# A change to a kernel

A Trainium2 kernel in Tile. Each change is traced through the code before it is run; then its result is given, and at the end why.

## The inputs

From the reference program:

~~~python
D_MODEL = 1024
BATCH = 1
SEQ = 2048
DEPTH = 1
CHUNK = 64
CONV_A_GROUPS = 8
CONV_A_GROUP_DIM = D_MODEL // 16
CONV_A_DIM = CONV_A_GROUPS * CONV_A_GROUP_DIM
CONV_A_WIDTH = 3
DN_HEADS = 4
DN_HEAD_DIM = D_MODEL // 8
DN_DIM = DN_HEADS * DN_HEAD_DIM
DN_CONV_WIDTH = 4
MIX_DIM = CONV_A_DIM + DN_DIM
IN_PROJ_DIM = 3 * CONV_A_DIM + 4 * DN_DIM + 2 * DN_HEADS
N_GROUPS = 4
EXPERTS_PER_GROUP = 8
N_EXPERTS = N_GROUPS * EXPERTS_PER_GROUP
TOP_K = 2
EXPERT_FF = D_MODEL // 2
MOE_BLOCK = 128
EPS = 1e-6
kernel_name = "hybrid_conv_deltanet_hmoe_block"
_drawn_inputs = setup_inputs
def setup_inputs(seed: int = 0) -> dict:
    key = jax.random.key(seed)
    ks = jax.random.split(key, 18)
    f32 = jnp.float32
    def normal(k, shape, scale):
        return jax.random.normal(k, shape, f32) * scale
    def gain(k, shape):
        return 1.0 + 0.05 * jax.random.normal(k, shape, f32)
    dt = jnp.exp(jax.random.uniform(ks[7], (DEPTH, DN_HEADS), f32, math.log(1e-3), math.log(1e-1)))
    return {
        "x": normal(ks[0], (BATCH, SEQ, D_MODEL), 1.0),
        "mix_norm_g": gain(ks[1], (DEPTH, D_MODEL)),
        "w_in": normal(ks[2], (DEPTH, D_MODEL, IN_PROJ_DIM), D_MODEL ** -0.5),
        "conv_a_w": normal(ks[3], (DEPTH, CONV_A_WIDTH, CONV_A_DIM), CONV_A_WIDTH ** -0.5),
        "conv_a_norm_g": gain(ks[4], (DEPTH, CONV_A_DIM)),
        "dn_conv_w": normal(ks[5], (DEPTH, DN_CONV_WIDTH, 3 * DN_DIM), DN_CONV_WIDTH ** -0.5),
        "dn_a_log": jnp.log(jax.random.uniform(ks[6], (DEPTH, DN_HEADS), f32, 1.0, 16.0)),
        "dn_dt_bias": dt + jnp.log(-jnp.expm1(-dt)),
        "dn_norm_g": gain(ks[8], (DEPTH, DN_HEAD_DIM)),
        "w_out": normal(ks[9], (DEPTH, MIX_DIM, D_MODEL), MIX_DIM ** -0.5),
        "ffn_norm_g": gain(ks[10], (DEPTH, D_MODEL)),
        "router_group_w": normal(ks[11], (DEPTH, D_MODEL, N_GROUPS), D_MODEL ** -0.5),
        "router_expert_w": normal(ks[12], (DEPTH, D_MODEL, N_EXPERTS), D_MODEL ** -0.5),
        "w_gate": normal(ks[13], (DEPTH, N_EXPERTS, D_MODEL, EXPERT_FF), D_MODEL ** -0.5),
        "w_up": normal(ks[14], (DEPTH, N_EXPERTS, D_MODEL, EXPERT_FF), D_MODEL ** -0.5),
        "w_down": normal(ks[15], (DEPTH, N_EXPERTS, EXPERT_FF, D_MODEL), EXPERT_FF ** -0.5),
        "final_norm_g": gain(ks[16], (D_MODEL,)),
    }
def setup_inputs(seed=0):
    import zlib
    import numpy as np
    out = dict(_drawn_inputs(seed))
    spreads = {}
    factors = {}
    for name, (base, spread) in spreads.items():
        noise = np.random.default_rng([zlib.crc32(name.encode()), seed]).standard_normal(out[name].shape)
        drawn = base * np.exp(spread * noise) if base else spread * noise
        out[name] = __import__('jax').numpy.asarray(drawn.astype(out[name].dtype))
    for name, factor in factors.items():
        out[name] = (out[name] * factor).astype(out[name].dtype)
    return out
~~~

## The kernel

This version passes the check below. Parts that the changes do not touch are left out, as marked.

~~~python
from contextlib import ExitStack, nullcontext
import concourse.bass as bass
import concourse.tile as tile
from concourse import mybir
from concourse.bass import ds
from concourse._compat import with_exitstack
F32 = mybir.dt.float32
F16 = mybir.dt.float16
BF16 = mybir.dt.bfloat16
I32 = mybir.dt.int32
AF = mybir.ActivationFunctionType
OP = mybir.AluOpType
# ... lines 13 to 15 left out
P = 128
S = 2048
D = 1024
KT = D // P
NT = S // P
NB = 4
TB = S // NB
CB = TB // P
H = 4
EPS = 1e-6
WS = 64.0
NE = 32
FF = 512
def bc(ap, shape):
    return ap.to_broadcast(shape)
@with_exitstack
def hybrid_block(ctx, tc, x, mix_g, w_in, ca_w, ca_g, dn_w, a_log, dt_bias, dn_g, w_out,
# ... lines 33 to 35 left out
    V, A, G, T = nc.vector, nc.scalar, nc.gpsimd, nc.tensor
    consts = ctx.enter_context(tc.tile_pool(name="consts", bufs=1))
    dram = ctx.enter_context(tc.tile_pool(name="dram", bufs=1, space=DRAM))
# ... lines 39 to 44 left out
    V.tensor_scalar(id32, jmp, 0.0, None, op0=OP.is_equal)
    id16 = consts.tile([P, P], F16, name="id16")
    G.tensor_scalar(id16, jmp, 0.0, None, op0=OP.is_equal)
    eps = consts.tile([P, 1], F32, name="eps")
    V.memset(eps, EPS)
    eps2 = consts.tile([P, 1], F32, name="eps2")
    V.memset(eps2, P * EPS * EPS)
    pcol = consts.tile([P, 73], F32, name="pcol")
    gw = consts.tile([P, KT], F32, name="gw")
    ydr = dram.tile([2, KT, P, S], F16, name="ydr")
# ... lines 55 to 71 left out
    def split(hi, lo, src, scale, eng=None):
        A.activation(hi, src, AF.Copy, scale=scale)
        (eng or V).scalar_tensor_tensor(lo, src, scale, hi, op0=OP.mult, op1=OP.subtract)
    def rsqrt(dst, src, scale, add=eps):
        A.activation(dst, src, AF.Ln, bias=add, scale=scale)
        A.activation(dst, dst, AF.Exp, scale=-0.5)
    with ExitStack() as ph1:
        cp = ph1.enter_context(tc.tile_pool(name="cp", bufs=1))
        hTp = ph1.enter_context(tc.tile_pool(name="hTp", bufs=1))
        wstp = ph1.enter_context(tc.tile_pool(name="wstp", bufs=2))
        whlp = ph1.enter_context(tc.tile_pool(name="whlp", bufs=6))
        accp = ph1.enter_context(tc.tile_pool(name="accp", bufs=2, space=PSUM))
        ahalo = cp.tile([P, 2], F32, name="ahalo")
        hT = [hTp.tile([P, 2, KT, TB], F16, name=f"hT{b}") for b in range(NB)]
        w_in_v = w_in[0].rearrange("(k p) c -> p k c", p=P)
        wbs = cp.tile([P, KT, 8], F32, name="wbs")
        wba = cp.tile([P, KT, 2, 8], F16, name="wba")
# ... lines 89 to 95 left out
        def halve_w(st):
            w = whlp.tile([P, 2, KT, P], F16, name="whl")
            split(w[:, 0], w[:, 1], st, WS)
# ... lines 99 to 109 left out
        def slices(g, n):
            for _ in range(n):
# ... lines 112 to 114 left out
        def merge(main, others):
# ... lines 116 to 125 left out
            for g in [main] + [o[0] for o in others]:
                for _ in g or ():
                    pass
        dn = ph1.enter_context(ExitStack())
        if True:
            one = dn.enter_context(tc.tile_pool(name="one", bufs=1))
            lng = dn.enter_context(tc.tile_pool(name="lng", bufs=2))
            two = dn.enter_context(tc.tile_pool(name="two", bufs=2))
            dp = dn.enter_context(tc.tile_pool(name="dp", bufs=3, space=PSUM))
            rp = dn.enter_context(tc.tile_pool(name="rp", bufs=2, space=PSUM))
            op = dn.enter_context(tc.tile_pool(name="op", bufs=1, space=PSUM))
            gmix = one.tile([P, D], F32, name="gmix")
            nc.scalar.dma_start(gmix, mix_g[0:1, :].to_broadcast([P, D]))
# ... lines 139 to 142 left out
            def load_x(b, c):
                pool, tag = ((two, "cv"), (two, "cv"), (two, "raw"), (two, "raw"))[c] if b == 0 else (wstp, "wst")
                xt = pool.tile([P, D], F32, name="xt", tag=tag)
                nc.sync.dma_start(xt, x2[b * TB + c * P:b * TB + (c + 1) * P, :])
                return xt
            def prep(b, xs=None):
                ss = two.tile([P, CB], F32, name="ss")
                for c in range(CB):
                    xt = xs[c] if xs else load_x(b, c)
                    pool, tag = (whlp, "whl") if b else (lng, "kq")
                    hh = pool.tile([P, 2, D], F16, name="hh", tag=tag)
                    A.activation(hh[:, 0], xt, AF.Square, accum_out=ss[:, c:c + 1])
                    (G if b > 1 or b and c % 2 else V).tensor_tensor(xt, xt, gmix, op=OP.mult)
                    rsqrt(ss[:, c:c + 1], ss[:, c:c + 1], 1.0 / D)
                    split(hh[:, 0], hh[:, 1], xt, ss[:, c:c + 1])
                    if b and PSPL:
                        yield 1
                    for i in range(2):
                        pt = dp.tile([P, KT, P], F16, name="d")
                        for k in range(KT):
                            pin(T.transpose(pt[:, k, :], hh[:, i, k * P:(k + 1) * P], id16), b and PPIN)
                        (A.copy if b>1 and i else V.tensor_copy)(hT[b][:, i, :, c * P:(c + 1) * P], pt)
                    yield 1
            gates = {}
            def gate_cols(b):
                pb = dp.tile([P, CB, 2, 8], F32, name="d")
                for c in range(CB):
                    cs = slice(c * P, (c + 1) * P)
# ... lines 171 to 174 left out
                A.activation(t8, pb[:, :, 1, :], AF.Copy, scale=1.0 / WS)
# ... lines 176 to 181 left out
                A.activation(nbeta, nbeta, AF.Exp, scale=-1.0)
# ... lines 183 to 186 left out
                V.tensor_tensor(z[:, 0], ba[:, :, 4:8], bc(dtb[:, None, :], [P, CB, H]), op=OP.add)
                V.tensor_scalar(z[:, 1], z[:, 0], -1.0, None, op0=OP.mult)
                V.tensor_tensor(z[:, 1], z[:, 0], z[:, 1], op=OP.max)
                A.activation(z[:, 1], z[:, 1], AF.Exp, scale=-1.0)
# ... lines 191 to 198 left out
                V.scalar_tensor_tensor(z[:, 0], z[:, 0], -1.0, bc(ea[:, None, :], [P, CB, H]), op0=OP.mult, op1=OP.mult)
# ... lines 200 to 212 left out
                pt = dp.tile([48, P], BF16, name="d")
                pin(T.transpose(pt, g3.rearrange("p a b -> p (a b)"), idb), b and GPIN)
                gr = cp.tile([48, P], BF16, name=f"grow{b}")
                V.tensor_copy(gr, pt)
                gates[b] = (beta, nbeta, nG, eG, gr)
            dscr = dram.tile([H, NB, 2, CB, 8, 16, 16], F32, name="dscr")
            state = {}
            rawprev = {}
            def stage1(h, b, ws, X):
# ... lines 222 to 226 left out
                for i in range(3):
                    acc = X["acc"][i] if i < len(X.get("acc", ())) else (yield from project(ws[i], b))
                    A.activation(raw[:, i, 3:], acc, AF.Copy, scale=1.0 / WS)
# ... lines 230 to 234 left out
                A.activation(zr, acc, AF.Copy, scale=1.0 / WS)
# ... lines 236 to 247 left out
                A.activation(sg[:, :, 0:3], cv, AF.Exp, scale=-1.0)
                A.activation(sg[:, :, 3], zc, AF.Exp, scale=-1.0)
                V.tensor_scalar(sg, sg, 1e18, None, op0=OP.min)
                A.activation(sg, sg, AF.Ln, bias=1.0)
                A.activation(sg, sg, AF.Exp, scale=-1.0)
# ... lines 253 to 257 left out
            def stage2(h, b, X):
# ... lines 259 to 262 left out
                A.activation(q2, qT, AF.Square, scale=P * EPS ** 0.5)
# ... lines 264 to 268 left out
                for c in range(CB):
                    A.activation(junk, pk[:, c], AF.Square, accum_out=kn[:, 0, c:c + 1])
                A.activation(kn[:, 0], kn[:, 0], AF.Ln, bias=eps)
                A.activation(kn[:, 1], kn[:, 0], AF.Exp, scale=-0.5)
                A.activation(kn[:, 2], kn[:, 0], AF.Exp, scale=0.5)
# ... lines 274 to 278 left out
                for c in range(CB):
                    u = c * H + h
                    T.matmul(pG[:, c], bc(sel[:, u:u + 1], [48, P]), grow, start=(c == 0), stop=False,
                             skip_group_check=True)
                eG = one.tile([P, CB, P], F32, name="eG")
                A.activation(eG, pG, AF.Exp)
                T.matmul(pG, idb, bc(mneg[:, None, :], [P, CB, P]), start=False, stop=True, skip_group_check=True)
# ... lines 286 to 291 left out
                G.tensor_tensor(kq, cv[:, :, 0:2], bc(eG[:, :, None, :], [P, CB, 2, P]), op=OP.mult)
                kd = lng.tile([P, CB, P], F32, name="kd")
                V.tensor_tensor(kd, pk, bc(DT[:, :, P - 1:P], [P, CB, P]), op=OP.mult)
# ... lines 295 to 313 left out
                pt = dp.tile([P, CB, P], F32, name="d")
                for c in range(CB):
                    T.transpose(pt[:, c], cv[:, c, 2, :], id32)
                vt = lng.tile([P, CB, P], F32, name="vt")
                V.tensor_tensor(vt, pt, bc(kn[:, 2, :, None], [P, CB, P]), op=OP.mult)
# ... lines 319 to 322 left out
                for i in range(1, 16):
                    q = pr[:, 0:i * i].rearrange("p (m j) -> p m j", m=i)
                    V.tensor_tensor(q, Ts[:, 0:i, 0:i].rearrange("p j m -> p m j"),
                                    bc(fs[:, None, 0:i, i], [32, i, i]), op=OP.mult)
# ... lines 327 to 335 left out
            def stage3(h, b, X):
                q2, eL, kq, kd, E, it, vt, d2, kn, zr = (X[n] for n in ("q2", "eL", "kq", "kd", "E", "it", "vt", "d2",
                                                                       "kn", "zr"))
                for _ in range(S3D):
                    yield 1
                Tm = one.tile([P, CB, P], F32, name="Tm")
                V.tensor_tensor(Tm.rearrange("p c (k m) -> p c k m", m=16),
                                bc(d2[:, :, None, :], [P, CB, 8, 16]), bc(bd[:, None, :, None], [P, CB, 8, 16]),
# ... lines 344 to 351 left out
                V.tensor_tensor(Yz.rearrange("p c (g q w) -> p c g q w", q=2, w=16)[:, :, :, 0],
                                py.rearrange("p c (g w) -> p c g w", w=16),
                                bc(part(lmask, 0)[:, None], [P, CB, 4, 16]), op=OP.mult)
# ... lines 355 to 363 left out
                lo, up = (slice(0, 32), slice(64, 96)), (slice(32, 64), slice(96, 128))
# ... lines 365 to 378 left out
                pt = dp.tile([h2, CB, h2], F32, name="d")
                for c in range(CB):
                    T.transpose(pt[:, c], U[0:h2, c, 0:h2], id32[0:h2, 0:h2])
                V.tensor_copy(Tm[0:h2, :, 0:h2], pt)
# ... lines 383 to 394 left out
                for c in range(CB):
# ... lines 396 to 409 left out
                    if not (b == NB - 1 and c == CB - 1):
# ... lines 411 to 424 left out
                A.activation(osq, po, AF.Square)
# ... lines 426 to 433 left out
            def store_y(m, b, y, pool):
                yh = pool.tile([P, 2, TB], F16, name="yh")
                split(yh[:, 0], yh[:, 1], y, 1.0)
# ... lines 437 to 439 left out
            for h in range(H):
                for b in range(NB):
# ... lines 442 to 452 left out
            def conv_a(m, b, ws):
                acc = yield from project(ws[0], b)
                cs = at("acs", [P, TB])
                A.activation(cs, acc, AF.Copy, scale=1.0 / WS)
# ... lines 457 to 472 left out
                A.activation(osq, cv, AF.Square)
# ... lines 474 to 485 left out
            def main2():
                for m in range(4):
                    nxt = load_ws(wcache.setdefault(H + m + 1, []), cols_a(m + 1) if m < 3 else ())
                    for b in range(NB):
# ... lines 490 to 507 left out
            acc0 = [accp.tile([P, TB], F32, name="acc") for _ in range(2)]
            p0 = prep(0, xs)
            ws = wcache[0] = []
            def tile0(c):
                cs = slice(c * P, (c + 1) * P)
# ... lines 513 to 533 left out
            split(wba[:, :, 0, :], wba[:, :, 1, :], wbs, WS)
# ... lines 535 to 544 left out
            pi, ji, sh = (mtmp[:, q].bitcast(I32) for q in (0, 1, slice(2, 4)))
# ... lines 546 to 556 left out
            V.scalar_tensor_tensor(pf[:, 2, :], pf[:, 1, :], 1.0, pf[:, 0, :], op0=OP.add, op1=OP.is_equal)
# ... lines 558 to 563 left out
            V.tensor_tensor(bd, pf[:, 0, 0:8], pf[:, 1, :].rearrange("p (b i) -> p b i", i=16)[:, :, 0], op=OP.is_equal)
            blocks(6)
            bones = cp.tile([P, P], F32, name="bones")
            V.tensor_tensor(bones, pf[:, 0, :], pf[:, 1, :], op=OP.is_equal)
# ... lines 568 to 585 left out
            for i in range(len(units) + 2):
# ... lines 587 to 591 left out
                if i < NB:
                    others.append((gate_cols(i) if i else gt0, GTN, GTP))
                if i + 1 < NB:
                    others.append((prep(i + 1), PREP[i], PRP))
                if i < len(units) and i % NB == NB - 1:
                    h = i // NB + 1
                    cols = [1536 + 512 * q + P * h for q in range(4)] if h < H else cols_a(0)
                    others.append((load_ws(wcache.setdefault(h, []), cols), len(cols)))
                if i < len(units):
                    merge(main1(i), others)
                else:
                    merge(slices(rest, 32), others)
            dn.close()
            o1 = ctx.enter_context(tc.tile_pool(name="o1", bufs=2, side="right", reuse_waits="tile"))
            o2 = ctx.enter_context(tc.tile_pool(name="o2", bufs=2, side="right", reuse_waits="tile"))
            opj = ctx.enter_context(ExitStack())
            wop = opj.enter_context(tc.tile_pool(name="wop", bufs=1, side="right", reuse_waits="tile"))
            yp = opj.enter_context(tc.tile_pool(name="yp", bufs=2, side="right", reuse_waits="tile"))
            ap = ph1.enter_context(tc.tile_pool(name="ap", bufs=1, reuse_waits="tile"))
            app = ph1.enter_context(tc.tile_pool(name="app", bufs=2, space=PSUM, reuse_waits="tile"))
            where.update({n: (ap, n) for n in ("au", "acv", "osq", "yh")}, pn=(app, "pn"), acs=(ap, "acs2"))
            wo = wop.tile([P, 2, KT, D], F16, name="wo")
            w_out_v = w_out[0].rearrange("(k p) c -> p k c", p=P)
            def load_wo():
                for k in range(KT):
                    st = wstp.tile([P, D], F32, name="wst")
                    nc.sync.dma_start(st, w_out_v[:, k, :])
                    split(wo[:, 0, k], wo[:, 1, k], st, WS)
                    yield 1
            merge(slices(rest, 48), [(load_wo(), KT)])
            for _ in rest:
                pass
    if "y" in dbg:
        nc.sync.dma_start(dbg["y"], ydr)
    if dbg.get("stop") == "y":
        return
    IO = bass.IndirectOffsetOnAxis
    SYNC = mybir.DependencyInfo(mybir.DependencyClass.Sync, mybir.DependencyReason.DATA)
# ... lines 630 to 637 stand in the diff
    acc_d = dram.tile([S, D], F32, name="acc_d")
    h2_d = dram.tile([S, 2 * D], F16, name="h2_d")
    gt_d = dram.tile([S * NE, 1], F32, name="gt_d")
    fl_d = dram.tile([S, 2], F32, name="fl_d")
    rt = ctx.enter_context(tc.tile_pool(name="rt", bufs=1, reuse_waits="tile"))
    moe = ctx.enter_context(ExitStack())
    mw = moe.enter_context(tc.tile_pool(name="mw", bufs=2, reuse_waits="tile"))
    mst = moe.enter_context(tc.tile_pool(name="mst", bufs=5, reuse_waits="tile"))
    stages = [mst]
    psA = moe.enter_context(tc.tile_pool(name="psA", bufs=3, space=PSUM, reuse_waits="tile"))
    psT = moe.enter_context(tc.tile_pool(name="psT", bufs=2, space=PSUM, reuse_waits="tile"))
    psL = moe.enter_context(tc.tile_pool(name="psL", bufs=2, space=PSUM, reuse_waits="tile"))
    psB = moe.enter_context(tc.tile_pool(name="psB", bufs=1, space=PSUM, reuse_waits="tile"))
    W = {}
    lastw = [None]
    nstage = [0]
    def stage(pool=None):
        if pool is None:
            nstage[0] += 1
            pool = stages[nstage[0] % len(stages)]
        return pool.tile([P, D], F32, name="mst")
    def load_part(key, e, i):
        if i < 2:
            if i == 0:
                W[key, 0] = mw.tile([P, 2, KT, 2, FF], F16, name="wgu")
            w = W[key, 0]
            vs = [src[0][ds(e, 1)].rearrange("o (k p) f -> p (o k) f", p=P) for src in (w_gate, w_up)]
            for k in range(i * KT // 2, (i + 1) * KT // 2):
                st = stage().rearrange("p (q f) -> p q f", q=2)
                for q in range(2):
                    lastw[0] = nc.sync.dma_start(st[:, q], vs[q][:, k, :]).ins
                split(w[:, 0, k], w[:, 1, k], st, gw[:, k:k + 1])
                yield 1
        else:
            w = mw.tile([P, 2, FF // P, D], F16, name="wd")
            W[key, 2] = w
            v = w_down[0][ds(e, 1)].rearrange("o (k p) f -> p (o k) f", p=P)
            for k in range(FF // P):
                st = stage()
                lastw[0] = nc.sync.dma_start(st, v[:, k, :]).ins
                split(w[:, 0, k], w[:, 1, k], st, WS)
# ... lines 679 to 681 left out
            yield from load_part(key, e, i)
    OH = rt.tile([P, 2, NT, NE], F16, name="OH")
    Ms = rt.tile([P, NT + 1, NE], F16, name="Ms")
    V.memset(Ms[:, 0], 0.0)
    pos = rt.tile([P, 2, NT], F32, name="pos")
    tok = rt.tile([P, NT], F32, name="tok")
    G.iota(tok, pattern=[[P, NT]], base=-S, channel_multiplier=1, allow_small_or_imprecise_dtypes=True)
    trs = rt.tile([P, P], F16, name="trs")
    V.tensor_scalar(trs, jmp, 0.0, None, op0=OP.is_gt)
    on16 = rt.tile([P, P], F16, name="on16")
    V.memset(on16, 1.0)
    iot = rt.tile([P, max(CAPS)], F32, name="iot")
    G.iota(iot, pattern=[[1, max(CAPS)]], base=0, channel_multiplier=0, allow_small_or_imprecise_dtypes=True)
    mhalf = rt.tile([P, 4], F32, name="mhalf")
    V.memset(mhalf, -0.5)
    pcolf = rt.tile([P, 1], F32, name="pcolf")
    G.iota(pcolf, pattern=[[0, 1]], base=0, channel_multiplier=1, allow_small_or_imprecise_dtypes=True)
    caps = rt.tile([NE, NE], F32, name="caps")
    for r, c in enumerate(CAPS):
        if r == 0 or CAPS[r - 1] != c:
            G.memset(caps[:, r:], float(c))
    dn8 = rt.tile([P, 8], F32, name="dn8")
    V.tensor_scalar(dn8, iot[:, 0:8], -1.0, 16.0, op0=OP.mult, op1=OP.add)
    wrs = o1.tile([P, KT, 36], F32, name="wrs", tag="hx", bufs=1)
    nc.scalar.dma_start(wrs[:, :, 0:4], rg_w[0].rearrange("(k p) c -> p k c", p=P))
    nc.scalar.dma_start(wrs[:, :, 4:36], re_w[0].rearrange("(k p) c -> p k c", p=P))
    wr = rt.tile([P, KT, 2, 36], F16, name="wr")
    for k in range(KT):
        split(wr[:, k, 0, :], wr[:, k, 1, :], wrs[:, k], gw[:, k:k + 1])
    CM = max(CAPS)
    tabT = psB.tile([NE, CM], F32, name="tabT", tag="b")
    tabE = rt.tile([NE, CM], F16, name="tabE")
    tabG = rt.tile([P, NE, 2], I32, name="tabG")
    tabS = rt.tile([P, NE, 2], I32, name="tabS")
    gix = rt.tile([P, NE, 2], I32, name="gix")
    selT = rt.tile([NE, NST], F16, name="selT")
# ... lines 718 to 723 stand in the diff
        m = o2.tile([P, CB, 1], F32, name="fm")
        V.tensor_reduce(m, oh, axis=AX, op=OP.max)
        V.tensor_tensor(oh, oh, bc(m, shape), op=OP.is_equal)
    def route(b):
        ts = slice(b * CB, (b + 1) * CB)
        sh4, sh8, sh32 = [P, CB, 4], [P, CB, 8], [P, CB, 4, 8]
        gl = o2.tile(sh4, F32, name="gl")
        m = o2.tile([P, 6, CB, 1], F32, name="rm")
        L = logits[b]
        V.tensor_reduce(m[:, 0], L[:, :, 0:4], axis=AX, op=OP.max)
        V.tensor_tensor(gl, L[:, :, 0:4], bc(m[:, 0], sh4), op=OP.subtract)
        goh = o2.tile(sh4, F32, name="goh")
        first_of(goh, gl, sh4, 4)
        A.activation(gl, gl, AF.Exp)
        yield 1
        V.tensor_reduce(m[:, 1], gl, axis=AX, op=OP.add)
        el = o2.tile(sh32, F32, name="el", bufs=1)
        V.tensor_tensor(el, L[:, :, 4:36].rearrange("p t (g e) -> p t g e", g=4), bc(goh[:, :, :, None], sh32),
                        op=OP.mult)
        s8 = o2.tile([P, 3, CB, 8], F32, name="s8")
        V.tensor_reduce(s8[:, 0], el.rearrange("p t g e -> p t e g"), axis=AX, op=OP.add)
        V.tensor_reduce(m[:, 2], s8[:, 0], axis=AX, op=OP.max)
        V.tensor_tensor(s8[:, 0], s8[:, 0], bc(m[:, 2], sh8), op=OP.subtract)
        yield 1
        first_of(s8[:, 1], s8[:, 0], sh8, 8)
        V.scalar_tensor_tensor(s8[:, 0], s8[:, 1], -3e38, s8[:, 0], op0=OP.mult, op1=OP.add)
        V.tensor_reduce(m[:, 2], s8[:, 0], axis=AX, op=OP.max)
        V.tensor_tensor(s8[:, 0], s8[:, 0], bc(m[:, 2], sh8), op=OP.subtract)
        yield 1
        first_of(s8[:, 2], s8[:, 0], sh8, 8)
        for k in range(2):
            V.tensor_tensor(OH[:, k, ts].rearrange("p t (g e) -> p t g e", g=4), bc(goh[:, :, :, None], sh32),
                            bc(s8[:, 1 + k, :, None, :], sh32), op=OP.mult)
        yield 1
        M = o2.tile([P, CB, NE], F16, name="M")
        V.tensor_tensor(M, OH[:, 0, ts], OH[:, 1, ts], op=OP.add)
        pp = psL.tile([P, CB, NE], F32, name="pl")
        for c in range(CB):
            t = b * CB + c
            V.tensor_tensor(Ms[:, t + 1], Ms[:, t], M[:, c], op=OP.add)
            T.matmul(pp[:, c], trs, M[:, c], start=True, stop=False)
            T.matmul(pp[:, c], on16, Ms[:, t], start=False, stop=True)
        yield 1
        pq = o2.tile([P, 2, CB, NE], F16, name="pq", bufs=1)
        V.tensor_tensor(pq, OH[:, :, ts], bc(pp[:, None], [P, 2, CB, NE]), op=OP.mult)
        V.tensor_reduce(pos[:, :, ts], pq, axis=AX, op=OP.add)
# ... lines 770 to 789 stand in the diff
        V.tensor_tensor(m[:, 5], m[:, 4], m[:, 2], op=OP.mult)
        gt = o2.tile([P, 2, CB, NE], F32, name="gt", bufs=1)
        for k in range(2):
# ... lines 793 to 798 stand in the diff
        yield 1
    def pick():
        pc = psL.tile([P, NE], F32, name="pl")
        T.matmul(pc, on16, Ms[:, 2 * CB], start=True, stop=True)
        kp = o2.tile([P, NE, 2], F32, name="kp", bufs=1)[:, :, 0]
        V.scalar_tensor_tensor(kp, pc, -float(NE), iot[:, 0:NE], op0=OP.mult, op1=OP.subtract)
        m = o2.tile([P, 1], F32, name="km")
        sel = o2.tile([P, NE], F32, name="sel", bufs=1)
        for e in range(NSP):
            V.tensor_reduce(m, kp, axis=AX, op=OP.max)
            V.tensor_scalar(sel, kp, m, None, op0=OP.is_equal)
            V.scalar_tensor_tensor(kp, sel, -1e6, kp, op0=OP.mult, op1=OP.add)
            jk = o2.tile([P, NE], F32, name="jk32", bufs=1)
            V.scalar_tensor_tensor(jk, iot[:, 0:NE], 1.0, sel, op0=OP.mult, op1=OP.mult, accum_out=sidf[:, e:e + 1])
            if e:
                V.scalar_tensor_tensor(sbig, sel, 1e6 - e, sbig, op0=OP.mult, op1=OP.add)
            else:
                V.tensor_scalar(sbig, sel, 1e6, None, op0=OP.mult)
            yield 1
        V.tensor_copy(sid, sidf[0:1])
        V.tensor_tensor(selT, bc(pcolf[0:NE], [NE, NST]), sidf[0:NE, 0:NST], op=OP.is_equal)
        yield 1
    def entries(w, r, i, src, end, ids):
        gfx = o2.tile([P, NE, 2], F32, name="gfx", tag="kp", bufs=1)
        V.tensor_scalar(tabS[0:w, r, i], src, float(S), None, op0=OP.add)
        V.tensor_scalar(gfx[0:w, r, i], src, float(S), float(end - 1), op0=OP.add, op1=OP.min)
        V.tensor_copy(tabG[0:w, r, i], gfx[0:w, r, i])
        V.scalar_tensor_tensor(gix[0:w, r, i], gfx[0:w, r, i], float(NE), ids, op0=OP.mult, op1=OP.add)
    tiles = {}
    logits = {}
    ybs = {}
    def load_yb(t):
        yb = yp.tile([P, 2, KT, 2 * P], F16, name="yb")
        for i in range(2):
            nc.sync.dma_start(yb[:, i], ydr[i, :, :, t * P:(t + 2) * P].rearrange("k p t -> p k t"))
        ybs[t] = ybs[t + 1] = yb
    def load_x(t):
        x1 = o1.tile([P, D], F32, name="x1")
        nc.sync.dma_start(x1, x2[t * P:(t + 1) * P, :])
        tiles[t] = [x1]
    def tile_a(t):
        c = t % 2
        x1 = tiles[t][0]
        yb = ybs[t]
        for n in range(2):
            po = psA.tile([P, FF], F32, name="a")
            q = 0
            for k in range(KT):
                for i, j in ((0, 0), (0, 1), (1, 0)):
                    T.matmul(po, yb[:, i, k, c * P:(c + 1) * P], wo[:, j, k, n * FF:(n + 1) * FF],
                             start=(q == 0), stop=(q == 3 * KT - 1))
                    q += 1
                    if q % 4 == 0:
# ... lines 852 to 865 stand in the diff
        hh = tiles.pop(t)[1]
        hx = o1.tile([P, 2, KT, P], F16, name="hx", bufs=1)
        for i in range(2):
# ... lines 869 to 875 stand in the diff
            T.matmul(pl, hx[:, 0, k], wr[:, k], start=(k == 0), stop=False)
            T.matmul(pl[:, 0], hx[:, 1, k], wr[:, k, 0], start=False, stop=(k == KT - 1))
        lt = o2.tile([P, 36], F32, name="lt")
        A.activation(lt, pl[:, 1], AF.Copy, scale=1.0 / WS)
        if t % CB == 0:
            logits[t // CB] = o2.tile([P, CB, 36], F32, name="L")
        V.scalar_tensor_tensor(logits[t // CB][:, t % CB], pl[:, 0], 1.0 / WS, lt, op0=OP.mult, op1=OP.add)
        yield 1
    class Job:
        def __init__(self, key, chunks):
# ... lines 886 to 899 stand in the diff
        yield 1
    def turn(J):
        J.xT = m2.tile([P, 2, KT, CM], F16, name="xT")
        off = 0
        for xr, (ix, gx, sx, cw) in zip(J.xr, J.chunks):
            for i in range(2):
                px = psT.tile([P, KT, P], F16, name="t")
                for k in range(KT):
                    T.transpose(px[:, k, 0:cw], xr[0:cw, i, k, :], id16[0:cw, 0:cw])
                V.tensor_copy(J.xT[:, i, :, off:off + cw], px[:, :, 0:cw])
                yield 1
            off += cw
    def gate_up(J):
        n, xT = J.n, J.xT
        J.ac = m2.tile([P, 2, FF // P, CM], F16, name="ac")
        for f in range(FF // P):
            pg = psA.tile([P, 2, 256], F32, name="a")
            for q in range(2):
                wq = W[J.key, 0]
                z = 0
                for k in range(KT):
                    for i, j in ((0, 0), (0, 1), (1, 0)):
                        T.matmul(pg[:, q, 0:n], wq[:, i, k, q, f * P:(f + 1) * P], xT[:, j, k, 0:n],
                                 start=(z == 0), stop=(z == 3 * KT - 1))
                        z += 1
                        if z % 12 == 0:
                            yield 1
            sl = m2.tile([P, CM], F32, name="sl")
            A.activation(sl[:, 0:n], pg[:, 0, 0:n], AF.Silu, scale=1.0 / WS)
            V.scalar_tensor_tensor(sl[:, 0:n], pg[:, 1, 0:n], ACS / WS, sl[:, 0:n], op0=OP.mult, op1=OP.mult)
            split(J.ac[:, 0, f, 0:n], J.ac[:, 1, f, 0:n], sl[:, 0:n], 1.0)
    def add(J):
        sc = []
        for yo, (ix, gx, sx, cw) in zip(J.yo, J.chunks):
            st = G.indirect_dma_start(out=acc_d, out_offset=IO(ap=sx, axis=0), in_=yo[0:cw], in_offset=None,
                                      bounds_check=S - 1, oob_is_err=False, compute_op=OP.add)
# ... lines 936 to 943 left out
    def down(J):
        n, ac, wd = J.n, J.ac, W[J.key, 2]
        J.yo = J.base or [o1.tile([P, D], F32, name="yo", tag="x1") for _ in J.chunks]
        if len(J.chunks) == 1:
            for q in range(2):
                py = psL.tile([P, FF], F32, name="pl")
                z = 0
                for k in range(FF // P):
                    for i, j in ((0, 0), (0, 1), (1, 0)):
                        T.matmul(py[0:n], ac[:, i, k, 0:n], wd[:, j, k, q * FF:(q + 1) * FF],
                                 start=(z == 0), stop=(z == 3 * FF // P - 1))
# ... lines 955 to 957 left out
                yq = J.yo[0][0:n, q * FF:(q + 1) * FF]
                if J.base:
                    V.scalar_tensor_tensor(yq, py[0:n], J.gs[0][0:n], yq, op0=OP.mult, op1=OP.add)
                else:
                    A.activation(yq, py[0:n], AF.Copy, scale=J.gs[0][0:n])
        else:
            yts = []
            def back(d2):
                q = d2 // 2
                if d2 % 2 == 0:
                    J.py = [psL.tile([P, FF], F32, name="pl") for _ in J.chunks]
                off = 0
                for py, (ix, gx, sx, cw) in zip(J.py, J.chunks):
                    for u in range(2):
                        c = (d2 % 2) * 2 + u
                        T.transpose(py[0:cw, c * P:(c + 1) * P], yts[d2][:, u, off:off + cw], id32)
                    off += cw
                if d2 % 2:
                    for yo, py, g, (ix, gx, sx, cw) in zip(J.yo, J.py, J.gs, J.chunks):
                        A.activation(yo[0:cw, q * FF:(q + 1) * FF], py[0:cw], AF.Copy, scale=g[0:cw])
            for d2 in range(4):
                pg = psA.tile([P, 2, 256], F32, name="a")
                for u in range(2):
                    d = 2 * d2 + u
                    z = 0
                    for k in range(FF // P):
                        for i, j in ((0, 0), (0, 1), (1, 0)):
                            T.matmul(pg[:, u, 0:n], wd[:, i, k, d * P:(d + 1) * P], ac[:, j, k, 0:n],
                                     start=(z == 0), stop=(z == 3 * FF // P - 1))
                            z += 1
                    yield 1
                yt = m2.tile([P, 2, CM], F32, name="yt", bufs=2)
# ... lines 990 to 1003 left out
    for t in range(NT):
        if t + 1 < NT:
            load_x(t + 1)
            if t % 2 == 0 and t + 2 < NT:
# ... lines 1008 to 1018 left out
    for _ in hid:
        pass
    opj.close()
    m2 = moe.enter_context(tc.tile_pool(name="m2", bufs=2, side="right", reuse_waits="tile"))
    mst2 = moe.enter_context(tc.tile_pool(name="mst2", bufs=5, side="right", reuse_waits="tile"))
# ... lines 1024 to 1028 left out
    bix = rt.tile([P, NT], I32, name="bix")
    eid = rt.tile([1, NE], I32, name="eid")
    ecol = rt.tile([NE, 1], F16, name="ecol")
    V.tensor_copy(ecol, pcolf[0:NE])
    ohr = rt.tile([NE, NE], F16, name="ohr")
    nblk = rt.tile([1, 1], I32, name="nblk")
    ov_d = dram.tile([P, NB2, 4], I32, name="ov_d")
    def ranks():
        pc = psL.tile([P, NE], F32, name="pl")
        T.matmul(pc, on16, Ms[:, NT], start=True, stop=True)
        V.tensor_copy(cnt, pc)
        V.tensor_scalar(ky, iot[:, 0:NE], -1.0, float(NE - 1), op0=OP.mult, op1=OP.add)
        V.scalar_tensor_tensor(ky, cnt, float(NE), ky, op0=OP.mult, op1=OP.add)
        V.tensor_tensor(ky, ky, sbig, op=OP.max)
# ... lines 1043 to 1045 left out
        V.scalar_tensor_tensor(sc32, ky[0:NE], 1.0, id32[0:NE, 0:NE], op0=OP.mult, op1=OP.mult, accum_out=rc[:, 0:1])
        V.scalar_tensor_tensor(sc32, ky[0:NE], rc[:, 0:1], on16[0:NE, 0:NE], op0=OP.is_gt, op1=OP.mult, accum_out=rc[:, 1:2])
        V.tensor_scalar(ohr, iot[0:NE, 0:NE], rc[:, 1:2], None, op0=OP.is_equal)
        V.scalar_tensor_tensor(sc32, ohr, 1.0, caps, op0=OP.mult, op1=OP.mult, accum_out=rc[:, 2:3])
        cc16 = rt.tile([NE, 2], F16, name="cc16")
# ... lines 1051 to 1053 left out
        T.matmul(pe[:, 0], bc(cc16[:, 0:1], [NE, P]), id16[0:NE, 0:NE], start=True, stop=True)
        T.matmul(pe[:, 1], bc(ecol, [NE, P]), ohr, start=True, stop=True)
        T.matmul(pe[:, 2], bc(cc16[:, 1:2], [NE, P]), id16[0:NE, 0:NE], start=True, stop=True)
# ... lines 1057 to 1059 left out
    def places():
        dyn = slice(NST, NE)
        for i, w in ((0, P), (1, CM - P)):
            pt = psL.tile([P, NE], F32, name="pl")
            T.matmul(pt[0:w], tabE[:, i * P:i * P + w], ohr, start=True, stop=True)
            entries(w, dyn, i, pt[0:w, dyn], S, eidf[0:w, dyn])
# ... lines 1066 to 1073 left out
    def others():
        m = o2.tile([P, 4, 2, NT], F32, name="om", tag="tk", bufs=1)
        fl = o2.tile([P, NT, 2], F32, name="fl", tag="pq", bufs=1)
        for i, row in ((0, last), (1, capE)):
            pq = o1.tile([P, 2, NT, NE], F32, name="pq2", tag="hx", bufs=1)
            V.tensor_tensor(pq, OH, bc(row[:, None, None, :], [P, 2, NT, NE]), op=OP.mult)
# ... lines 1080 to 1082 left out
        V.tensor_tensor(m[:, 1], pos, m[:, 1], op=OP.is_ge)
# ... lines 1084 to 1094 left out
    def visits():
        for l in range(LAST):
            G.indirect_dma_start(out=flp[:, l], out_offset=None, in_=fl_d,
                                 in_offset=IO(ap=tabG[:, NE - LAST + l, 0:1], axis=0))
            yield 1
        to = tabS[:, NE - LAST:, 0]
# ... lines 1101 to 1105 left out
    def overflows():
        V.tensor_tensor(nov, cnt, capE, op=OP.subtract)
        V.tensor_scalar(nov, nov, 0.0, float(P - 1), op0=OP.max, op1=OP.add)
        ni = o2.tile([P, NE], I32, name="ni", tag="sel", bufs=1)
        V.tensor_copy(ni, nov)
        V.tensor_scalar(ni, ni, 7, None, op0=OP.arith_shift_right)
# ... lines 1112 to 1114 left out
        sft = o2.tile([P, NE], F32, name="sft", tag="jk32", bufs=1)
# ... lines 1116 to 1120 left out
        V.tensor_tensor(nov, oend, nov, op=OP.subtract)
        yield 1
    def overflow():
        tk = o2.tile([P, 5, 2, NT], F32, name="tk", bufs=1)
        rk, cp_, tmp, hi, val = (tk[:, i] for i in range(5))
        vi = o2.tile([P, 2, NT], I32, name="vi", tag="pq", bufs=1)
        sh = [P, 2, NT, NE]
        for dst, row in ((cp_, capE), (rk, nov)):
            pq = stage(mst).rearrange("p (k t e) -> p k t e", k=2, e=NE)
            V.tensor_tensor(pq, OH, bc(row[:, None, None, :], sh), op=OP.mult)
            V.tensor_reduce(dst, pq, axis=AX, op=OP.add)
        V.tensor_tensor(val, pos, cp_, op=OP.is_ge)
        V.tensor_tensor(val, val, bc(tok[:, None, :], [P, 2, NT]), op=OP.mult)
        V.tensor_tensor(hi, pos, cp_, op=OP.subtract)
        V.tensor_scalar(hi, hi, 0.0, None, op0=OP.max)
        V.tensor_copy(vi, hi)
        V.tensor_scalar(vi, vi, 7, None, op0=OP.arith_shift_right)
        V.tensor_copy(tmp, vi)
        V.scalar_tensor_tensor(hi, tmp, -float(P), hi, op0=OP.mult, op1=OP.add)
        V.tensor_tensor(rk, rk, tmp, op=OP.add)
        pt = psB.tile([P, NB2], F32, name="tab2", tag="b")
        for k in range(2):
            for b in range(NB):
                ts = slice(b * CB, (b + 1) * CB)
                Ao = o2.tile([P, CB, P], F16, name="Ao", tag="Aoh")
                V.tensor_tensor(Ao, bc(iot[:, None, 0:P], [P, CB, P]), bc(hi[:, k, ts, None], [P, CB, P]),
                                op=OP.is_equal)
                Bf = o2.tile([P, CB, NB2], F16, name="Bf", tag="oht")
                V.tensor_tensor(Bf, bc(iot[:, None, 0:NB2], [P, CB, NB2]), bc(rk[:, k, ts, None], [P, CB, NB2]),
                                op=OP.is_equal)
                V.tensor_tensor(Bf, Bf, bc(val[:, k, ts, None], [P, CB, NB2]), op=OP.mult)
                for c in range(CB):
                    t = b * CB + c
                    T.matmul(pt, Ao[:, c], Bf[:, c], start=(k == 0 and t == 0), stop=(k == 1 and t == NT - 1))
        oex = o2.tile([P, NB2], F32, name="oex", tag="gt", bufs=1)
        sh = [P, NE, NE]
        for q in range(2):
            big = stage(mst).rearrange("p (a b) -> p a b", a=NE)
            V.tensor_tensor(big, bc(iot[:, q * NE:(q + 1) * NE, None], sh), bc(oend[:, None, :], sh), op=OP.is_ge)
            V.tensor_reduce(oex[:, q * NE:(q + 1) * NE], big, axis=AX, op=OP.add)
        V.tensor_scalar(oex, oex, float(NE - 1), None, op0=OP.min)
        ovt = mst.tile([P, NB2, 4], I32, name="ovt", tag="mst")
        V.tensor_scalar(ovt[:, :, 0], pt, float(S), None, op0=OP.add)
        ovf = o2.tile([P, NB2], F32, name="ovf", tag="el", bufs=1)
        V.tensor_scalar(ovf, pt, float(S), float(S - 1), op0=OP.add, op1=OP.min)
        V.tensor_copy(ovt[:, :, 1], ovf)
        V.scalar_tensor_tensor(ovt[:, :, 2], ovf, float(NE), oex, op0=OP.mult, op1=OP.add)
        V.tensor_copy(ovt[:, :, 3], oex)
        nc.gpsimd.dma_start(ov_d, ovt)
    GU, DN = 17, 9
    early = [Job(e, [(tabG[0:C1, e, 0:1], gix[0:C1, e, 0:1], tabS[0:C1, e, 0:1], C1)]) for e in range(NST)]
    order = []
    lo_, hi_ = NST, NE - LAST
    while lo_ < hi_:
        order.append(lo_)
        lo_ += 1
        if lo_ < hi_:
            hi_ -= 1
            order.append(hi_)
    order += range(NE - LAST, NE)
    jobs = list(early)
    for r in order:
# ... lines 1183 to 1189 stand in the diff
    def drain(*gs):
        for g in gs:
            for _ in g:
                pass
    GT = 2
    loads, adds, outs = [], [], []
    def apart(st, others):
        for o in others:
            tc.declare_no_dep(st.ins, o.ins, reason="rows of other tokens")
    def square(x, s, n=P):
        jk = m2.tile([P, D], F16, name="jk", tag="yt")
        A.activation(jk[0:n], x, AF.Square, accum_out=s)
    def root(s):
        V.tensor_scalar(s, s, 1.0 / D, EPS, op0=OP.mult, op1=OP.add)
        G.tensor_tensor(s, s, mhalf[0:s.shape[0], 0:s.shape[1]], op=OP.pow)
    def gain(x, s, n=P, dst=None):
        V.scalar_tensor_tensor(x if dst is None else dst, x, s, gfin[0:n], op0=OP.mult, op1=OP.mult)
    def store_rows(x, ix, more=True):
        st = G.indirect_dma_start(out=out2, out_offset=IO(ap=ix, axis=0), in_=x, in_offset=None,
                                  bounds_check=S - 1, oob_is_err=False)
        if more:
            apart(st, outs)
            outs.append(st)
    xs = {}
    def load_tiles(t0):
        for t in range(t0, t0 + GT):
            xs[t] = stage()
            st = G.indirect_dma_start(out=xs[t], out_offset=None, in_=acc_d,
                                      in_offset=IO(ap=bix[:, t:t + 1], axis=0), bounds_check=S - 1,
                                      oob_is_err=False)
            apart(st, adds)
            for o in sums:
                tc.add_manual_dep(st.ins, o.ins.name, SYNC, reason="the sums of the experts before")
            loads.append(st)
            yield 1
    def norm_tiles(t0):
        s = o2.tile([P, GT], F32, name="ss4")
# ... lines 1227 to 1236 left out
    def rows_of(ix, cw, xf):
        G.indirect_dma_start(out=xf[0:cw], out_offset=None, in_=acc_d, in_offset=IO(ap=ix, axis=0))
        return xf[0:cw]
    def norm_rows(x, dst=None):
        n = x.shape[0]
        s = o2.tile([P, 1], F32, name="ss1", bufs=4)[0:n]
# ... lines 1243 to 1252 left out
    def sums_before(J):
        J.so = rows_of(J.chunks[0][0], J.n, m2.tile([P, D], F32, name="so", bufs=1))
        yield 1
    def second_sums(J, l):
# ... lines 1257 to 1259 left out
        s = o2.tile([P, 1], F32, name="ss1", bufs=4)[0:n]
# ... lines 1261 to 1268 left out
    def part(j, i):
# ... lines 1270 to 1272 left out
        if i == 0:
            src = sid if r < NSP else eid
            with tc.issue_after(lastw[0]):
# ... lines 1276 to 1278 left out
    drain(prio(seq(tile_b(NT - 1), rts, route(NB - 1), fetch(early[0]), fetch(early[1]), turn(early[0]), ranks()), 200))
# ... lines 1280 to 1286 left out
    for j, J in enumerate(jobs):
# ... lines 1288 to 1290 left out
        tl = GT * l if 0 <= l and GT * l < NT else None
# ... lines 1292 to 1306 left out
        if l == 0:
            gfin = o1.tile([P, D], F32, name="gfin", tag="hx", bufs=1)
            nc.sync.dma_start(gfin, fin_g.rearrange("(o d) -> o d", o=1).to_broadcast([P, D]))
# ... lines 1310 to 1335 left out
    with tc.For_i(0, nb_, 1) as i:
        overflow()
        ox = o2.tile([P, 4], I32, name="ox")
# ... lines 1339 to 1348 left out
def kernel(**inputs):
# ... lines 1350 to 1360 left out
    args.append(nc.dram_tensor("out_0_dram", (1, S, D), F32, kind="ExternalOutput").ap())
# ... lines 1362 to 1365 left out
~~~

## The check

Each version is built for the chip and then run in the instruction-level simulator with its race detector on. The run must end, and the outputs must be finite and agree with the reference within bounds. A version can fail by a data race, a semaphore race, a deadlock, NaN or inf, wrong values, a read of memory that it has not written, or a refusal by the build. The simulator fills memory that was never written with NaN and refuses most reads of bytes that still belong to an earlier tile. Tile gives a tile its slot at its first write; tiles of one tag take their slots in the order in which the code first writes them, while other ready work may be reordered; a deadlock over slots is found when the kernel is built.

## Change 1, to the kernel above

~~~diff
--- before.py
+++ after.py
@@ -630,8 +630,8 @@
     NSP = 3
     NST = 2
     C1 = P
-    CAPS = [C1, C1, C1, 216, 188, 176, 172, 164, 160, 156, 152, 148, 148, 144, 144, 144, 140, 136, 136, 136,
-            132, 132, 128, 128, 124, 124, 124, 120, 120, 120, 116, 112]
+    CAPS = [C1, C1, C1, 216, 192, 176, 176, 168, 160, 160, 152, 152, 152, 144, 144, 144, 144, 136, 136, 136,
+            136, 136, 128, 128, 128, 128, 128, 128, 128, 128, 128, 112]
     NB2 = 2 * NE
     LAST = 9
     ACS = 4.0
@@ -718,6 +718,14 @@
     sbig = rt.tile([P, NE], F32, name="sbig")
     sidf = rt.tile([P, NSP], F32, name="sidf")
     sid = rt.tile([1, NSP], I32, name="sid")
+    def latest(*es):
+        es = [e.engine for e in es or (A, V)]
+        found = {}
+        for i in reversed(nc.cur_bb.bb.instructions):
+            if i.engine in es:
+                found.setdefault(i.engine, i)
+                if len(found) == len(es):
+                    return list(found.values())
     def first_of(oh, val, shape, n):
         V.scalar_tensor_tensor(oh, val, 0.0, bc(dn8[:, None, 0:n] if len(shape) == 3 else dn8[:, 0:n], shape),
                                op0=OP.is_ge, op1=OP.mult)
@@ -770,20 +778,30 @@
         yield 1
         oht = o2.tile([P, 2, CB, NE], F16, name="oht")
         V.tensor_tensor(oht, OH[:, :, ts], bc(tok[:, None, ts, None], [P, 2, CB, NE]), op=OP.mult)
+        Aoh = [o2.tile([P, CB, CM], F16, name="Aoh") for _ in range(2)]
+        def table(k, w):
+            V.tensor_tensor(Aoh[k][:, :, w], bc(iot[:, None, w], [P, CB, w.stop - w.start]),
+                            bc(pos[:, k, ts, None], [P, CB, w.stop - w.start]), op=OP.is_equal)
+            for c in range(CB):
+                T.matmul(tabT[:, w], oht[:, k, c], Aoh[k][:, c, w], start=(b == 0 and k == 0 and c == 0),
+                         stop=(b == NB - 1 and k == 1 and c == CB - 1), skip_group_check=True)
         for k in range(2):
-            Aoh = o2.tile([P, CB, CM], F16, name="Aoh")
-            V.tensor_tensor(Aoh, bc(iot[:, None, 0:CM], [P, CB, CM]), bc(pos[:, k, ts, None], [P, CB, CM]),
-                            op=OP.is_equal)
-            for c in range(CB):
-                T.matmul(tabT, oht[:, k, c], Aoh[:, c], start=(b == 0 and k == 0 and c == 0),
-                         stop=(b == NB - 1 and k == 1 and c == CB - 1), skip_group_check=True)
+            table(k, slice(0, CM if b < NB - 1 else C1))
             yield 1
+        held = ExitStack()
         if b == NB - 1:
-            V.tensor_copy(tabE, tabT)
+            V.tensor_copy(tabE[:, 0:C1], tabT[:, 0:C1])
             p0 = psL.tile([P, NST], F32, name="pl")
             T.matmul(p0, tabE[:, 0:C1], selT, start=True, stop=True)
             entries(C1, slice(0, NST), 0, p0, S, sidf[:, 0:NST])
+            mark = latest(V)[0]
             yield 1
+            with tc.issue_after(mark):
+                for k in range(2):
+                    table(k, slice(C1, CM))
+                V.tensor_copy(tabE[:, C1:], tabT[:, C1:])
+            yield 1
+            held.enter_context(tc.issue_after(mark))
         A.activation(m[:, 2], m[:, 2], AF.Exp)
         V.scalar_tensor_tensor(m[:, 3], m[:, 2], 1.0, m[:, 1], op0=OP.add, op1=OP.mult)
         V.reciprocal(m[:, 4], m[:, 3])
@@ -793,6 +811,7 @@
             V.scalar_tensor_tensor(gt[:, k], OH[:, k, ts], 1.0 / (WS * ACS), bc(m[:, 4 + k], [P, CB, NE]),
                                    op0=OP.mult, op1=OP.mult)
         V.tensor_tensor(gt[:, 0], gt[:, 0], gt[:, 1], op=OP.add)
+        held.close()
         nc.gpsimd.dma_start(gt_d[b * TB * NE:(b + 1) * TB * NE, :].rearrange("(t p e) o -> p t (e o)", p=P, e=NE),
                             gt[:, 0])
         yield 1
@@ -852,14 +871,23 @@
                         yield 1
             V.scalar_tensor_tensor(x1[:, n * FF:(n + 1) * FF], po, 1.0 / WS, x1[:, n * FF:(n + 1) * FF],
                                    op0=OP.mult, op1=OP.add)
-        hh = o1.tile([P, 2, D], F16, name="hh")
-        tiles[t].append(hh)
-        ss = o2.tile([P, 1], F32, name="ss2")
-        A.activation(hh[:, 0], x1, AF.Square, accum_out=ss)
+            if n == 0:
+                hh = o1.tile([P, 2, D], F16, name="hh")
+                tiles[t].append(hh)
+                ss = o2.tile([P, 2], F32, name="ss2")
+            if t == NT - 1:
+                A.activation(hh[:, 0, n * FF:(n + 1) * FF], x1[:, n * FF:(n + 1) * FF], AF.Square, scale=D ** -0.5,
+                             accum_out=ss[:, n:n + 1])
+        if t < NT - 1:
+            A.activation(hh[:, 0], x1, AF.Square, accum_out=ss[:, 0:1])
+            V.tensor_scalar(ss[:, 0:1], ss[:, 0:1], 1.0 / D, EPS, op0=OP.mult, op1=OP.add)
+        else:
+            V.tensor_scalar(ss[:, 0:1], ss[:, 0:1], ss[:, 1:2], EPS, op0=OP.add, op1=OP.add)
         nc.scalar.dma_start(acc_d[t * P:(t + 1) * P, :], x1)
-        V.tensor_scalar(ss, ss, 1.0 / D, EPS, op0=OP.mult, op1=OP.add)
+        ss = ss[:, 0:1]
         G.tensor_tensor(ss, ss, mhalf[:, 0:1], op=OP.pow)
-        split(hh[:, 0], hh[:, 1], x1, ss)
+        for h in (slice(0, D),) if t < NT - 1 else (slice(0, FF), slice(FF, D)):
+            split(hh[:, 0, h], hh[:, 1, h], x1[:, h], ss)
         nc.sync.dma_start(h2_d[t * P:(t + 1) * P, :], hh.rearrange("p a b -> p (a b)"))
         yield 1
     def tile_b(t):
@@ -869,7 +897,10 @@
             pt = psT.tile([P, KT, P], F16, name="t")
             for k in range(KT):
                 T.transpose(pt[:, k, :], hh[:, i, k * P:(k + 1) * P], id16)
-            A.activation(hx[:, i], pt, AF.Copy)
+            if i and t == NT - 1:
+                V.tensor_copy(hx[:, i], pt)
+            else:
+                A.activation(hx[:, i], pt, AF.Copy)
             yield 1
         pl = psL.tile([P, 2, 36], F32, name="pl")
         for k in range(KT):
@@ -886,14 +917,18 @@
             self.key, self.chunks = key, chunks
             self.n = sum(c[3] for c in chunks)
             self.base = None
+    def even(n):
+        return max(n, min(-(-n // 16) * 16, CM - P if n <= CM - P else P))
     def gather(J, pool, tag, end=S):
         J.xr, J.gs = [], []
         for ix, gx, sx, cw in J.chunks:
+            cw = even(cw)
             xr = pool.tile([P, 2, KT, P], F16, name="xr", tag=tag)
             G.indirect_dma_start(out=xr[0:cw].rearrange("p a k c -> p (a k c)"), out_offset=None, in_=h2_d[0:end, :],
                                       in_offset=IO(ap=ix, axis=0))
             J.xr.append(xr)
         for ix, gx, sx, cw in J.chunks:
+            cw = even(cw)
             g = o2.tile([P, 1], F32, name="gs", bufs=6)
             G.indirect_dma_start(out=g[0:cw], out_offset=None, in_=gt_d[0:end * NE, :], in_offset=IO(ap=gx, axis=0))
             J.gs.append(g)
@@ -1183,7 +1218,7 @@
         ch = []
         for i, cw in enumerate((min(CAPS[r], P), CAPS[r] - P)):
             if cw > 0:
-                ch.append((tabG[0:cw, r, i:i + 1], gix[0:cw, r, i:i + 1], tabS[0:cw, r, i:i + 1], cw))
+                ch.append((tabG[0:even(cw), r, i:i + 1], gix[0:even(cw), r, i:i + 1], tabS[0:cw, r, i:i + 1], cw))
         jobs.append(Job(r, ch))
     def fetch(J):
         yield from gather(J, o1, "hh")
~~~

### Trace

1. The hunks in order.
 - `CAPS`: new per-rank row counts; the maximum stays 216, so `CM` stays 216.
 - `latest`: new helper scanning `nc.cur_bb.bb.instructions` backwards.
 - `route`, tables: two `Aoh` tiles (o2, tag "Aoh", 2 slots); `tabT` (one PSUM bank) in the last block filled in columns 0:128, then 128:216; `tabE` copied in two parts; `issue_after(mark)` twice.
 - `route`, gates: `held.close()` before the `gt_d` store.
 - `tile_a`: `hh` and `ss` allocated at n == 0; `ss` is [P, 2]; the last tile squares and splits by halves.
 - `tile_b`: one PSUM copy of the last tile moves from ScalarE to VectorE.
 - `even`, `gather` and the job list: gathers take more rows.

2. Do the new `CAPS` fit the code that takes them? The first line holds 3+1+1+2+1+2+3+4+3 = 20 entries and the second 2+9+1 = 12, so 32 = `NE`. They do not increase from rank 3 on, as the ranking needs. `caps` is refilled wherever the value changes, so `capE` and the jobs come from the same list. Two-chunk jobs are ranks 3 to 21; rank 22 is 128 and single, as before. The last nine ranks (23 to 31) are 128 or 112, one chunk each, so `J.chunks[0][0]` still describes a whole job in `sums_before`.

3. `even` by hand, with `CM - P` = 88. Rank 3: 216-128 = 88 rounds to 96, clipped to 88. Rank 4: 64 stays. Rank 7: 40 becomes 48. Rank 10: 24 becomes 32. Rank 17: 8 becomes 16. First chunks: 128 takes the other arm, `P`, giving 128; 112 gives 112. No result exceeds 88 for a second chunk or 128 for a first.

4. Are the added index rows written? `places` loops `for i, w in ((0, P), (1, CM - P))` and calls `entries(w, dyn, i, ...)`, which writes `tabG[0:w]` and `gix[0:w]` for all ranks from `NST`. Second chunks read at most 88 rows, all of them written. Values: an empty slot gives 0 + 2048, clipped by `end - 1` to 2047; `gix` is token*32 + expert, below 65536. Both gathers stay inside `h2_d` and `gt_d`.

5. Can the extra rows reach a result? `turn` uses `xr[0:cw]` with the chunk's own `cw`, `down` uses `g[0:cw]`, and `sx` keeps `tabS[0:cw, ...]`. The extra rows are fetched and dropped. In `sums_before`, `J.n` is 128 and the index slice has `even` of that, the same number, so shapes agree. The overflow job's chunk is in lines left out; if it is 128 rows, `even` leaves it alone.

6. `route` for b = 0: `table(0, slice(0, 216))` writes `Aoh[0]` and runs four matmuls, the first with start; `table(1, ...)` does the same with `Aoh[1]`, but with no start. These are the former instructions on the same columns. For b = 1 and 2 no start is given, so the columns accumulate. Both tiles are first written in the order 0, 1, as before, and each block's pair needs the two slots its predecessor releases after its matmuls.

7. b = 3: `table(k, slice(0, 128))` writes only columns 0:128 of each `Aoh`, and the matmuls read `Aoh[k][:, c, w]` with the same `w`. Then `table(k, slice(128, 216))` writes and reads 128:216. No unwritten column is read. Both tiles stay live until the second pass, occupying both slots; no third "Aoh" tile is requested within this route, so no slot cycle arises. The next user is `Ao` in the overflow loop.

8. Does the accumulation survive the split? The only start is b = 0, k = 0, c = 0, over all 216 columns. Stop comes at k = 1, c = 3 of the first pass, and again in the second. The Trainium skill's PSUM page states that `last_mm` has no observable effect and bits stay set until the next `first_mm` covering the bank and quadrant. None falls there: `p0` is a `psL` tile in another bank. So columns 128:216 go on adding. The calls carry `skip_group_check=True`.

9. Is there a bank conflict? `V.tensor_copy(tabE[:, 0:C1], tabT[:, 0:C1])` reads the bank into which TensorE then writes columns 128:216. The columns are disjoint, but a collision goes by bank and quadrant. Both use the one tile `tabT`, and Tile serializes two engines' accesses to one bank within a tensor, so the matmuls wait for the copy and the second copy waits for the matmuls.

10. `tabE` readers: `p0` reads 0:C1 after the first copy. `places` reads 0:128 and 128:216; it needs `ohr`, which `ranks()` computes, and `ranks()` stands after `route(NB - 1)` in the drained `seq`. Both parts are written before it.

11. Can `issue_after` make a cycle? `mark` is the last VectorE instruction traced, the end of `entries` at the latest. Every edge runs from a later instruction back to it, and `mark` depends on `p0`, `tabE` and `selT`, all traced earlier. The first block holds no `yield`; `held` is entered after the yield and closed before the next, with only arithmetic between, so no other generator is caught inside. For b < 3 `held` is empty and `close` does nothing. That `nc.cur_bb.bb.instructions` lists the traced instructions is not shown; with it `latest(V)` returns a one-element list.

12. `tile_a`, t < 15: `ss[:, 0:1]` receives the full sum, then 1/D and EPS. Column 1 is never written and never read. t = 15: each half is squared with scale 1024^-0.5 = 1/32, so the accumulators hold sum/1024 per half; `V.tensor_scalar(ss0, ss0, ss[:, 1:2], EPS, add, add)` gives mean + EPS. A [P, 1] scalar plus an immediate is legal on VectorE, and both inputs start at partition 0. Values match the old formula.

13. Hazards on the halves: the n = 0 square reads `x1[:, 0:512]` after the VectorE add that wrote it, and the n = 1 add touches the other half. `split` overwrites the squares in `hh[:, 0]`, on the same tile, so Tile orders it. Both halves fill all of `hh` before the `h2_d` store. `h` is local and not used earlier in `tile_a`.

14. `hh` of tile 15 is now first written at n = 0. It needs tile 13's slot. `tile_b(NT - 1)` alone is left for the final drain, so `tile_b(13)` is in the loop; its exact place is in omitted lines. Its transposes depend on nothing from tile 15's `hh`, so no cycle shows.

15. `V.tensor_copy(hx[:, i], pt)` reads fp16 PSUM and writes SBUF: reads of any dtype are allowed.

16. Weighing: no fault was found. The riskiest new access is TensorE writing `tabT[:, 128:216]` beside VectorE's read of the same bank, closed by Tile's same-bank serialization and by the single start at b = 0. What remains is the unseen behaviour of `latest` and of the overflow job's chunk. The forecast is a pass.

Verdict before the run: it passes the check (chance of passing: 85 in 100).

### Result

The version passed the check. It also gave the right result on a Trainium2 chip.

## Why change 1 passed

A near version read memory that it had not written, or went out of bounds:

~~~text
RuntimeError: Attempt to read data for sbuf tensor gix_8825 (id: 825) accessed memory that's potentially conflicting with
  - gates0_574 (line 179, id: 55)
~~~

From that version to this one:

~~~diff
--- before.py
+++ after.py
@@ -919,5 +919,5 @@
             self.base = None
     def even(n):
-        return -(-n // 16) * 16
+        return max(n, min(-(-n // 16) * 16, CM - P if n <= CM - P else P))
     def gather(J, pool, tag, end=S):
         J.xr, J.gs = [], []
~~~

`places` runs `for i, w in ((0, P), (1, CM - P))` and calls `entries(w, dyn, i, ...)`, so column 1 of `tabG` and `gix` is written in rows 0 to 87 only: `CM - P` is 216 - 128 = 88. The change widens both gathers in `gather` to `even(cw)` rows, and the job list slices `gix[0:even(cw), r, i:i + 1]` to match. A second chunk must therefore never ask for more than 88 rows.

The near version's `even` was `-(-n // 16) * 16`. Among the ranked jobs only rank 3 differs: 216 - 128 = 88 became 96, reading rows 88 to 95, which nothing writes. The message names `gix_8825` and the earlier tile `gates0_574`: those bytes had no write under the new name. The read is likely the `gt_d` gather, whose offsets are `gx`; the message does not name the instruction. `tabG` has the same unwritten rows there, but the message does not name it.

The passing line, `min(-(-n // 16) * 16, CM - P if n <= CM - P else P)`, gives 88 for that chunk; 64, 48, 32 and 16 for the others stay below it, and first chunks stay at 128 or 112. The extra rows are dropped, since `turn` and `down` use the unrounded `cw`. The deciding rule, no read of bytes still held by an earlier tile, comes from the message; the row counts come from the code.

The trace in hindsight. The forecast was right. Steps 3 and 4 decided it: 88 rounds to 96 and is clipped to 88, and `entries` with `w` = 88 writes exactly the rows that second chunks read. The weighing put `tabT` first, while the near version failed on the index rows, which those two steps had already closed. Step 5's overflow chunk, step 14's place of `tile_b(13)` and step 11's instruction list rested on left-out lines or unseen behaviour; the pass settles them for this run.

To carry over. When a change rounds up the row count of an indirect gather, compare the rounded count for every job with the rows its index tile is actually written in, above all the largest chunk, where the rounding can step past the writer's width.
